# A change to a kernel

A Trainium2 kernel in Tile. Each change is traced through the code before it is run; then its result is given, and at the end why.

## The inputs

From the reference program:

~~~python
D_MODEL = 1024
BATCH = 1
SEQ = 2048
DEPTH = 1
DEC_BATCH = 1
DEC_SEQ = 256
PAST_LEN = 128
HEAD_DIM = 64
M_HEADS = 8
M_WIDTH = M_HEADS * HEAD_DIM
A_HEADS = 8
A_KV_HEADS = 2
A_WIDTH = A_HEADS * HEAD_DIM
KV_WIDTH = A_KV_HEADS * HEAD_DIM
MIX_WIDTH = M_WIDTH + A_WIDTH
N_GATES = 4 * M_HEADS
IN_COLS = 4 * M_WIDTH + N_GATES + A_WIDTH + 2 * KV_WIDTH
D_FF = 2816
CONV_W = 3
GRID_W = 64
CHUNK = 64
Q_BLOCK = 128
ROPE_THETA = 10000.0
EPS = 1e-6
kernel_name = "hybrid_mlstm_gqa_convffn_encoder"
_drawn_inputs = setup_inputs
def setup_inputs(seed: int = 0) -> dict:
    key = jax.random.key(seed)
    ks = jax.random.split(key, 20)
    nrm = jax.random.normal
    f32 = jnp.float32
    forget_bias = jnp.tile(jnp.linspace(3.0, 6.0, M_HEADS, dtype=f32), 2)
    b_gates = jnp.concatenate([
        0.1 * nrm(ks[0], (DEPTH, 2 * M_HEADS), f32),
        forget_bias[None] + 0.1 * nrm(ks[1], (DEPTH, 2 * M_HEADS), f32),
    ], axis=-1)
    conv_center = jnp.array([0.0, 1.0, 0.0], f32).reshape(1, 3, 1)
    return {
        "x_prompt": nrm(ks[2], (BATCH, SEQ, D_MODEL), f32),
        "x_sample": nrm(ks[3], (DEC_BATCH, DEC_SEQ, D_MODEL), f32),
        "w_in": nrm(ks[4], (DEPTH, D_MODEL, IN_COLS), f32) * D_MODEL ** -0.5,
        "b_gates": b_gates,
        "mh_norm_w": 1.0 + 0.05 * nrm(ks[5], (DEPTH, M_WIDTH), f32),
        "q_norm_w": 1.0 + 0.05 * nrm(ks[6], (DEPTH, HEAD_DIM), f32),
        "k_norm_w": 1.0 + 0.05 * nrm(ks[7], (DEPTH, HEAD_DIM), f32),
        "w_out": nrm(ks[8], (DEPTH, MIX_WIDTH, D_MODEL), f32) * MIX_WIDTH ** -0.5,
        "norm1_w": 1.0 + 0.05 * nrm(ks[9], (DEPTH, D_MODEL), f32),
        "norm2_w": 1.0 + 0.05 * nrm(ks[10], (DEPTH, D_MODEL), f32),
        "w_up": nrm(ks[11], (DEPTH, D_MODEL, 2 * D_FF), f32) * D_MODEL ** -0.5,
        "conv_w": conv_center + 0.3 * nrm(ks[12], (DEPTH, CONV_W, 2 * D_FF), f32),
        "conv_b": 0.01 * nrm(ks[13], (DEPTH, 2 * D_FF), f32),
        "w_down": nrm(ks[14], (DEPTH, D_FF, D_MODEL), f32) * D_FF ** -0.5,
        "final_norm_w": 1.0 + 0.05 * nrm(ks[15], (D_MODEL,), f32),
    }
def setup_inputs(seed=0):
    import zlib
    import numpy as np
    out = dict(_drawn_inputs(seed))
    spreads = {}
    factors = {'q_norm_w': 8.0, 'k_norm_w': 8.0, 'conv_b': 7.639, 'mh_norm_w': 3.215}
    for name, (base, spread) in spreads.items():
        noise = np.random.default_rng([zlib.crc32(name.encode()), seed]).standard_normal(out[name].shape)
        drawn = base * np.exp(spread * noise) if base else spread * noise
        out[name] = __import__('jax').numpy.asarray(drawn.astype(out[name].dtype))
    for name, factor in factors.items():
        out[name] = (out[name] * factor).astype(out[name].dtype)
    return out
~~~

## The kernel

This version passes the check below. Parts that the changes do not touch are left out, as marked.

~~~python
from contextlib import ExitStack
import numpy as np
import concourse.bass as bass
import concourse.tile as tile
from concourse import mybir
from concourse.masks import make_identity
F32 = mybir.dt.float32
F32R = mybir.dt.float32r
AF = mybir.ActivationFunctionType
ALU = mybir.AluOpType
AX = mybir.AxisListType
PSUM = bass.MemoryType.PSUM
DRAM = bass.MemoryType.DRAM
P = 128
D = 1024
NCC = D // P
T1, T2 = 2048, 256
T = T1 + T2
NT = T // P
NT1 = T1 // P
HD = 64
FF = 2816
NFC = FF // P
EPS = 1e-6
NEG = -1e30
ACOL = 2048
MPRI = 2000
STORE = "sync"
SCB = 4
MB = 2
MJ = 1
BLK = 768
BT = 256
# ... lines 34 to 40 stand in the diff
MXE = 4
LASTP = 3
OW3 = 3
OTB = 3
MXB = 8
LAGO = 2
AB = 3
NH = 386
NW = 2 * NH + 1
DT = (0, 2 * NH, 2 * NH + BLK, T)
APRI = 1000
WB = 8
RST = 512
QZB = 2
RWM = 4
S1B = 2
DMB = 3
KWB = 2
CSTEP = 1
# ... lines 60 to 68 stand in the diff
XB = 6
PLAG = 2
ZT = 3
SG = 3
RS = 2
TP = 4
V, G = "vector", "gpsimd"
P0 = ((V, G),) * 4
P1 = ((V, G),) * 7
LOP = ()
DLAG = 6
SEGS = ((0, NT1), (NT1, NT))
def f32(ap):
    return ap.bitcast(F32)
class Ctx:
    pass
def rstd_of(g, pool, ms, n, name):
    nc = g.nc
    r = pool.tile([P, n], F32, tag="rstd", name=name)
    nc.gpsimd.tensor_scalar(r, ms, EPS, None, ALU.add)
    nc.gpsimd.tensor_tensor(r, r, g.mhalf[:, 0:n], ALU.pow)
    return r
def split(g, hi, lo, src, r, col=None):
    nc = g.nc
    nc.sync.dma_start(r, src)
    nc.scalar.activation(hi, r, AF.Copy, scale=1.0 if col is None else col)
    if col is None:
        nc.vector.tensor_tensor(lo, r, f32(hi), ALU.subtract)
    else:
        nc.vector.scalar_tensor_tensor(lo, r, col, f32(hi), ALU.mult, ALU.subtract)
def load_split(g, hi, lo, src, pool, name, step, col=None, bufs=2):
    n = src.shape[-1]
    for k in range(0, n, step):
        r = pool.tile([P, step], F32, tag="raw", name=f"{name}_{k}", bufs=bufs)
        split(g, hi[:, k:k + step], lo[:, k:k + step], src[:, k:k + step], r, col)
def rstd_bc(g, sp, pp, sqs, n, ptag, name, bufs=1):
    nc = g.nc
    k = n // P
    ps = pp.tile([P, 512], F32, tag=ptag, name="rs_" + name, bufs=bufs)
    for t in range(k):
        for i, sq in enumerate(sqs):
            nc.tensor.matmul(ps[:, 504 + 2 * t:506 + 2 * t], sq[:, t * P:(t + 1) * P], g.ones, start=i == 0,
                             stop=i == len(sqs) - 1)
    r = sp.tile([P, 4], F32, tag="rcol", name="rcol_" + name)[:, 0:k]
    nc.vector.tensor_scalar(r, ps[:, 504:504 + 2 * k].rearrange("p (t o) -> p t o", o=2)[:, :, 0], EPS, None, ALU.add)
    nc.gpsimd.tensor_tensor(r, r, g.mhalf[:, 0:k], ALU.pow)
    for t in range(k):
        nc.tensor.matmul(ps[:, t * P:(t + 1) * P], r[:, t:t + 1].to_broadcast([P, P]), g.ident, start=True, stop=True)
    return ps[:, 0:n]
def phase_a(g, tc, sw, st_x, after_x, after_mm, after_pj):
    nc = g.nc
    with ExitStack() as st:
        sp = st.enter_context(tc.tile_pool(name="a_s", bufs=2, reuse_waits="tile"))
        cp = st.enter_context(tc.tile_pool(name="a_c", bufs=1, reuse_waits="tile"))
        pp = st.enter_context(tc.tile_pool(name="a_p", bufs=2, space=PSUM, reuse_waits="tile"))
        st_f = st.enter_context(ExitStack())
        wp = st_f.enter_context(tc.tile_pool(name="a_w", bufs=1, reuse_waits="tile"))
        sf = st_f.enter_context(tc.tile_pool(name="a_f", bufs=2, reuse_waits="tile"))
        st_j = st.enter_context(ExitStack())
        pj_ = st_j.enter_context(tc.tile_pool(name="a_j", bufs=2, space=PSUM, reuse_waits="tile"))
        sx = st_x.enter_context(tc.tile_pool(name="a_x", bufs=2, side="right", reuse_waits="tile"))
        pp.tile([P, 2, P], F32R, tag="pk", name="place_pk")
        qkw = cp.tile([P, 2, HD], F32, name="qkw")
        rot = cp.tile([P, 2, HD], F32, name="rot")
        tab = cp.tile([P, NT1, 2, 2, HD], F32, name="tab")
        bgb = cp.tile([P, 32], F32, name="bgb")
        gps = [cp.tile([P, 2, 64], F32, name=f"gp{k}") for k in range(3)]
        ws = [wp.tile([P, 2, 800], F32R, name=f"w_a{c}") for c in range(NCC)]
        nTs = {}
        order = list(range(NT1, NT)) + list(range(NT1))
        first = [sw.tile([P, D], F32, tag="w", name=f"first{k}", bufs=WB) for k in range(8)]
        xw = [first[k].rearrange("p (c t) -> p c t", c=NCC) for k in range(NX0)]
        def front(i):
            b, c0 = i // 2, (i % 2) * P
            nT = nTs[i] = sf.tile([P, NCC, 2, P], F32R, tag="nT", name=f"n1T{i}", bufs=3)
            n = order.index(i)
            x = xw[n] if n < NX0 else sx.tile([P, NCC, P], F32, tag="x", name=f"x{i}", bufs=3)
            nc.sync.dma_start(x, g.xT[b, :, :, c0:c0 + P])
            xq = sx.tile([P, NCC, P], F32, tag="xq", name=f"xq{i}", bufs=2)
            nc.scalar.activation(xq, x, AF.Square, scale=1.0 / 32.0)
            sq = sf.tile([P, P], F32, tag="sq", name=f"sq{i}")
            if n == 0:
                nc.vector.tensor_reduce(sq, xq.rearrange("p c t -> p t c"), AX.X, ALU.add)
            else:
                for k in (4, 2):
                    nc.gpsimd.tensor_tensor(xq[:, 0:k], xq[:, 0:k], xq[:, k:2 * k], ALU.add)
                nc.gpsimd.tensor_tensor(sq, xq[:, 0], xq[:, 1], ALU.add)
            r = rstd_bc(g, sf, pp if n else pj_, [sq], P, "rs" if n else "pj", f"a{i}", bufs=2)
            nc.vector.tensor_tensor(x, x, r.unsqueeze(1).to_broadcast([P, NCC, P]), ALU.mult)
            nc.scalar.activation(nT[:, :, 0, :], x, AF.Copy)
            nc.vector.tensor_tensor(nT[:, :, 1, :], x, f32(nT[:, :, 0, :]), ALU.subtract)
            g.st.dma_start(g.n1_d[b, :, :, :, c0:c0 + P], f32(nT))
        def weights(cs):
            for c in cs:
                r = first[NX0 + c] if NX0 + c < 8 else sx.tile([P, D], F32, tag="x", name=f"ra{c}", bufs=3)
                split(g, ws[c][:, 0, :], ws[c][:, 1, :], g.w_a[c], r[:, 0:800], g.n1w[:, c:c + 1])
        def tables():
            nc.sync.dma_start(bgb, g.b_gates.to_broadcast([P, 32]))
            for n in (slice(0, 4), slice(4, NT1)):
# ... lines 168 to 177 left out
            for t in (qkw, rot):
                nc.vector.tensor_scalar(t[:, 0, :], t[:, 0, :], 0.125, None, ALU.mult)
        def tables2(n):
            eng = nc.vector if n.start < TDVE else nc.gpsimd
            for a in (1, 0):
                for r, t in enumerate((qkw, rot)):
                    eng.tensor_tensor(tab[:, n, a, r, :], tab[:, n, 0, r, :],
                                            t[:, a:a + 1, :].to_broadcast([P, n.stop - n.start, HD]), ALU.mult)
        def mm(*tiles):
            pjs = [pj_.tile([P, 1024], F32, tag="pj", name=f"pj{i}", bufs=2) for i in tiles]
            cols = ((0, 512), (512, 800))
            if tiles[0] == order[0]:
                steps = [(t, z, c) for c in range(NCC) for t in range(len(tiles)) for z in cols]
            else:
                steps = [(0, z, c) for z in cols for c in range(NCC)]
            for t, (c0, c1), c in steps:
                for k, (a, b) in enumerate(((0, 0), (0, 1), (1, 0))):
                    nc.tensor.matmul(pjs[t][:, c0:c1], nTs[tiles[t]][:, c, a, :], ws[c][:, b, c0:c1],
                                     start=(c == 0 and k == 0), stop=(c == NCC - 1 and k == 2))
            for i in tiles:
                nTs.pop(i)
            return pjs
        def post1(i, pj):
            qk = sp.tile([P, 10, HD], F32, tag="qk", name=f"qk{i}")
            nc.scalar.activation(qk, pj[:, 0:640].rearrange("p (h d) -> p h d", d=HD), AF.Copy)
            v = sp.tile([P, 2, 2, HD], F32R, tag="v", name=f"v{i}", bufs=2)
            pv = pj[:, 640:768].rearrange("p (h d) -> p h d", d=HD)
            nc.scalar.activation(v[:, :, 0], pv, AF.Copy)
            nc.vector.tensor_tensor(v[:, :, 1], pv, f32(v[:, :, 0]), ALU.subtract)
            nc.scalar.dma_start(g.v_d[:, :, i].rearrange("g p a d -> p g a d"), f32(v))
            gt = g.gtm[:, i]
            nc.vector.tensor_tensor(gt, pj[:, 768:800].rearrange("p (a k) -> p a k", a=2),
                                    bgb.rearrange("p (a k) -> p a k", a=2), ALU.add)
            xh = sp.tile([P, 10, HD], F32, tag="xh", name=f"xh{i}", bufs=1)
            nc.scalar.activation(xh, qk, AF.Square, scale=0.125)
# ... lines 213 to 217 left out
            t1 = sp.tile([P, 10, HD], F32, tag="t1", name=f"t1_{i}")
            t2 = sp.tile([P, 10, HD], F32, tag="t2", name=f"t2_{i}", bufs=1)
# ... lines 220 to 238 left out
        def gates(i0, n):
            f = g.gtm[:, i0:i0 + n, 1, :]
            t4 = sp.tile([P, 4, 4, 16], F32, tag="t4", name=f"t4_{i0}", bufs=1)
# ... lines 242 to 298 left out
def gate_math(g, tc):
# ... lines 300 to 302 left out
    for (c0, c1) in SEGS:
# ... lines 304 to 307 left out
    with ExitStack() as st:
        sp = st.enter_context(tc.tile_pool(name="g_s", bufs=1, side="right", reuse_waits="tile"))
        pp = st.enter_context(tc.tile_pool(name="g_p", bufs=1, space=PSUM, side="right", reuse_waits="tile"))
# ... lines 311 to 319 left out
        end = (select("e_last", [[0, P]], -(P - 1), 1), select("e_first", [[0, P]], 0, -1))
# ... lines 321 to 338 left out
        nm = sp.tile([P, 2, NT, 8], F32, name="nm")
        nc.vector.tensor_tensor(nm, b.rearrange("p n b h -> p b n h"), mt, ALU.subtract)
        pe = []
        for d in range(2):
            pe.append(pp.tile([P, 2, NT, 8], F32, tag="pb" if d else "pt", name=f"pe{d}"))
# ... lines 344 to 348 left out
        for d in range(2):
            nc.vector.tensor_copy(nml[:, d], pe[d][:, 1])
            for (c0, c1) in SEGS:
                dst, src = (slice(c0 + 1, c1), slice(c0, c1 - 1))[::1 - 2 * d]
# ... lines 353 to 359 left out
        nc.scalar.activation(tok(3), mt, AF.Exp, scale=-1.0)
# ... lines 361 to 378 left out
def attention(g, tc, s1, s2, pp):
    nc = g.nc
    sp = s1
# ... lines 382 to 388 left out
    def load_kv(grp, k0, k1, after=None):
# ... lines 390 to 392 left out
        sp = s2 if n == NT1 else s1
# ... lines 394 to 439 left out
        s.nm = "%d_%d" % s.qs[0][0:2]
# ... lines 441 to 452 left out
    def maxstep(s):
        t, z0 = s.todo.pop(0)
        w = min(512, s.nk * P - z0 * 512)
        ps = pp.tile([P, 512], F32, tag="sc", name=f"px{s.nm}_{t}_{z0}")
# ... lines 457 to 469 left out
    def scores(s, kp):
# ... lines 471 to 473 left out
        for z in range(2):
            ps = pp.tile([P, 512], F32, tag="sc", name=f"ps{s.nm}_{kp}_{z}")
# ... lines 476 to 551 left out
def mlstm(g, tc, s1, sp, sw, sn, pj_, pm):
# ... lines 553 to 559 left out
    def weights(p):
# ... lines 561 to 568 left out
        for i in range(NT):
            s.C.append(sp.tile([P, 2, 65], F32, tag="C", name=f"C{p}_{i}", bufs=NT))
        for b in range(NB):
            s.kT.append(s1.tile([P, BT], F32, tag="kT", name=f"mkT{p}_{b}", bufs=NB))
            s.qb.append(s1.tile([P, 2, 2, P], F32, tag="qb", name=f"qb{p}_{b}", bufs=NB))
            s.va.append(s1.tile([P, 2, 2, 65], F32, tag="va", name=f"va{p}_{b}", bufs=NB))
# ... lines 575 to 581 left out
        nm = f"{s.p}_{b}"
# ... lines 583 to 605 left out
        nm = f"{s.p}_{b}"
# ... lines 607 to 636 left out
        nm = f"{s.p}_{b}"
# ... lines 638 to 648 left out
    def upd(s, i):
        nm = f"{s.p}_{i}"
        kw = s.kw.pop(i)
        pu = pm.tile([P, 2, 130], F32, tag="m", name="mu" + nm)
        lo, hi = SEGS[0] if i < NT1 else SEGS[1]
# ... lines 654 to 662 left out
        for (c0, c1) in SEGS:
# ... lines 664 to 669 left out
    def out_a(s, i):
        nm = f"{s.p}_{i}"
# ... lines 672 to 675 left out
        for d in range(2):
# ... lines 677 to 679 left out
            for h in range(2):
                nc.scalar.activation(o.dm[:, d, h], o.dm[:, d, h], AF.Exp,
                                     bias=tm[:, i, 0, d, 2 * s.p + h:2 * s.p + h + 1])
# ... lines 683 to 688 left out
    def out_b(s, i, o):
        nm = f"{s.p}_{i}"
# ... lines 691 to 701 left out
        o.s1 = sp.tile([P, 2, 2, 65], F32, tag="s1", name="s1" + nm, bufs=S1B)
        nc.vector.tensor_tensor(o.s1, pI.rearrange("p h d e -> p d h e"),
                                tm[:, i, 2, :, s.hs].unsqueeze(3).to_broadcast([P, 2, 2, 65]), ALU.mult)
    def out_c(s, i, o):
        nm = f"{s.p}_{i}"
        s1 = o.s1
# ... lines 708 to 727 left out
    def out_d(s, i, o):
        nm = f"{s.p}_{i}"
# ... lines 730 to 732 left out
        if s.p < LASTP:
            nc.scalar.activation(mx, pT, AF.Copy, scale=mhw[:, s.p:s.p + 1])
        else:
            nc.vector.tensor_tensor(mx, pT, s.og[i // 2][:, (i % 2) * P:(i % 2) * P + P], ALU.mult)
# ... lines 737 to 752 left out
    def out_steps(s):
        os_ = {}
        s.og = {}
        for i in range(NT + DLAG):
            if s.p == LASTP and i % 2 == 0 and i < NT:
                proj_qo(s, i // 2)
            if DLAG <= i:
                with tc.high_priority(offset=MPRI):
                    out_d(s, i - DLAG, os_.pop(i - DLAG))
# ... lines 762 to 772 left out
    for p in range(4):
        with tc.high_priority(offset=MPRI):
            recur(s)
        outs = out_steps(s)
        if p < 3:
            s2 = weights(p + 1)
            ps = proj_steps(s2)
            for _ in range(4):
                yield next(outs)
            while True:
                a, b = next(outs, None), next(ps, None)
                if a is None and b is None:
# ... lines 785 to 787 left out
        else:
            yield from outs
def phase_c(g, sn, sp, pp, wps):
# ... lines 791 to 793 left out
    def weights(c):
        wo.append([wps[c // 4].tile([P, 2, 512], F32R, tag="w", name=f"wo{c}_{k}", bufs=WB) for k in range(2)])
        for k, w in enumerate(wo[c]):
            t = sp.tile([P, 512], F32, tag="x", name=f"ro{c}_{k}", bufs=CX)
            split(g, w[:, 0, :], w[:, 1, :], g.w_out[0, c * P:c * P + P, 512 * k:512 * k + 512], t)
    def loads(b):
        mx = []
        x = [sp.tile([P, 2, BT], F32, tag="x", name=f"cx{b}_{z}", bufs=CX) for z in range(4)]
        for z in range(4):
            for o in range(2):
                c = 2 * z + o
                if b % 2:
                    m = sp.tile([P, 2, BT], F32R, tag="mx", name=f"cmx{b}_{c}", bufs=MXB)
                else:
                    m = sn.tile([P, 2, BT], F32R, tag="nT", name=f"cmx{b}_{c}", bufs=NTB)
                nc.sync.dma_start(f32(m[:, 1]), g.mix_d[b, :, c])
                nc.scalar.activation(m[:, 0], f32(m[:, 1]), AF.Copy)
                nc.vector.tensor_tensor(m[:, 1], f32(m[:, 1]), f32(m[:, 0]), ALU.subtract)
                mx.append(m)
# ... lines 813 to 815 left out
    def mm(b, z, mx):
        po = pp.tile([P, 2, BT], F32, tag="po", name=f"po{b}_{z}")
        for o in range(2):
            n = slice(((2 * z + o) % 4) * P, ((2 * z + o) % 4 + 1) * P)
            for c in range(NCC):
                for k, (a, h) in enumerate(((0, 0), (0, 1), (1, 0))):
                    nc.tensor.matmul(po[:, o], wo[c][z // 2][:, a, n], mx[c][:, h, :],
                                     start=(c == 0 and k == 0), stop=(c == NCC - 1 and k == 2))
        return po
    def post(b, z, x, po, acc):
        nc.vector.tensor_tensor(x[z], po, x[z], ALU.add)
        g.st.dma_start(g.x1_d[b, :, 2 * z:2 * z + 2], x[z])
        q = acc if z == 0 else sp.tile([P, 2, BT], F32, tag="sq", name=f"csq{b}_{z}", bufs=1)
        nc.scalar.activation(q, x[z], AF.Square, scale=1.0 / 32.0)
        if z:
            nc.gpsimd.tensor_tensor(acc, acc, q, ALU.add)
    def tail(b, x, acc):
        nc.gpsimd.tensor_tensor(acc[:, 0], acc[:, 0], acc[:, 1], ALU.add)
        r = rstd_bc(g, sp, pp, [acc[:, 0]], BT, "r", f"c{b}")
        for z in range(4):
            for o in range(2):
                nc.vector.scalar_tensor_tensor(x[z][:, o], x[z][:, o], g.n2w[:, 2 * z + o:2 * z + o + 1],
                                               r, ALU.mult, ALU.mult)
            g.st.dma_start(g.n2_d[:, 2 * z:2 * z + 2, b * BT:(b + 1) * BT], x[z])
        g.normed.add(b)
    for c in range(NCC):
        weights(c)
        if c % WSTEP == WSTEP - 1:
            yield None
    prev = None
    for b in range(NB):
        yield 2 * b
        x, mx = loads(b)
        for z in range(4):
            po = mm(b, z, mx)
            if z == 0:
                if prev is not None:
                    tail(*prev)
                acc = sp.tile([P, 2, BT], F32, tag="acc", name=f"cacc{b}", bufs=1)
            post(b, z, x, po, acc)
            if z < 3:
                yield None
        prev = (b, x, acc)
# ... lines 859 to 864 stand in the diff
    nc = g.nc
    n = (DT[b + 1] - DT[b]) // 2
    if k[0] == "t":
        i, h = SUMS[k]
        src = g.n2t_d[b, i, :, :, h]
    else:
        t = DT[b] + n * (int(k[1]) - 1)
        src = g.n2_d[:, NCC // 2 * (int(k[0]) - 1):, t:t + n]
    for z in range(0, NCC // 2, 2):
        hi, lo = (ops[k][:, z:z + 2, a, 0:n] for a in range(2))
        nc.sync.dma_start(f32(lo), src[:, z:z + 2, 0:n])
        nc.scalar.activation(hi, f32(lo), AF.Copy)
        getattr(nc, engs[z // 2]).tensor_tensor(lo, f32(lo), f32(hi), ALU.subtract)
SUMS = {"t1": (0, 0), "t3": (0, 1), "t4": (1, 0), "t2": (1, 1)}
def n2_sums(g, pool, b, c, engs=("gpsimd",) * 4):
    nc = g.nc
    n = (DT[b + 1] - DT[b]) // 2
    rs = []
    for k in range(2):
        r = pool.tile([P, D], F32, tag="raw", name=f"rn{b}_{c}_{k}", bufs=RW)[:, 0:2 * n].rearrange("p (h t) -> p h t", h=2)
        nc.sync.dma_start(r, g.n2_d[:, c + NCC // 2 * k, DT[b]:DT[b + 1]].rearrange("p (h t) -> p h t", h=2))
        rs.append(r)
    (b11, b12), (b21, b22) = ((r[:, 0], r[:, 1]) for r in rs)
    for eng, (o, p, q) in zip(engs, ((b11, b12, b11), (b12, b22, b12), (b22, b22, b11), (b21, b21, b22))):
# ... lines 889 to 922 stand in the diff
            nc.scalar.activation(o, p, AF.Copy)
        def add(o, p, q):
# ... lines 925 to 1098 stand in the diff
    g.nc = nc
    g.st = getattr(nc, STORE)
    g.__dict__.update(aps)
    with ExitStack() as st:
        dp = st.enter_context(tc.tile_pool(name="dram", bufs=1, space=DRAM))
        kp = st.enter_context(tc.tile_pool(name="konst", bufs=1))
        def pool(stack, name, **kw):
            return stack.enter_context(tc.tile_pool(name=name, reuse_waits="tile", **kw))
        def dram(name, shape):
            setattr(g, name, dp.tile(shape, F32, name=name))
        dram("n1_d", [NB, P, NCC, 2, BT])
        dram("n2_d", [P, NCC, T])
# ... lines 1111 to 1116 stand in the diff
        dram("nm_d", [NT, 16, P])
        dram("og_d", [4, NB, P, 2, P])
        g.ident = kp.tile([P, P], F32, name="ident")
        make_identity(nc, g.ident)
        g.identr = kp.tile([P, P], F32R, name="identr")
        nc.vector.tensor_copy(g.identr, g.ident)
        g.mhalf = kp.tile([P, 16], F32, name="mhalf")
        nc.gpsimd.memset(g.mhalf, -0.5)
        g.ones = kp.tile([P, 2], F32, name="ones")
        nc.gpsimd.memset(g.ones, 1.0)
        nw = kp.tile([P, 3, NCC], F32, name="nw")
        nc.sync.dma_start(nw, g.norms)
        g.n1w, g.n2w, g.fw = (nw[:, k] for k in range(3))
        s_wo = st.enter_context(ExitStack())
        with ExitStack() as s2:
            ab = pool(s2, "ab", bufs=1)
            g.tm = ab.tile([P, NT, 4, 2, 8], F32, name="tm")
            g.dec = ab.tile([P, 4, 2, NT], F32, name="dec")
            sw = pool(s_wo, "m_w", bufs=1, side="right")
            g.raw = pool(s_wo, "m_r", bufs=2, side="right")
            s_m = s2.enter_context(ExitStack())
            with ExitStack() as s3:
                rp = pool(s3, "rowp", bufs=1)
                g.rows = rp.tile([40, 2, T], F32, name="rows")
                g.gtm = rp.tile([P, NT, 2, 16], F32, name="gtm")
                def after_x():
                    g.sn = pool(s_wo, "m_n", bufs=1, side="right")
                def after_mm():
                    g.sm = pool(s_m, "m_s", bufs=2, side="right")
                def after_pj():
                    g.pj = pool(s_m, "m_j", bufs=MJ, space=PSUM, side="right")
                phase_a(g, tc, sw, s3.enter_context(ExitStack()), after_x, after_mm, after_pj)
                gate_math(g, tc)
            sm2 = pool(s_m, "m_o", bufs=2, side="right")
            pm = pool(s_m, "m_p", bufs=MB, space=PSUM, side="right")
            sk = pool(s2, "b_k", bufs=1)
            sa = pool(s2, "b_s", bufs=2)
            pa = pool(s2, "b_p", bufs=SCB, space=PSUM)
            def after_m():
# ... lines 1156 to 1158 left out
                pc = pool(s_wo, "c_p", bufs=2, space=PSUM, side="right")
                return phase_c(g, g.sn, sc, pc, (sw, swo))
            rest = run_both(g, tc, attention(g, tc, sa, sk, pa), mlstm(g, tc, g.sm, sm2, sw, g.sn, g.pj, pm), after_m)
        with ExitStack() as s2:
            s1 = pool(s2, "d_1", bufs=2)
            pd = pool(s2, "d_u", bufs=2, space=PSUM)
            ops = n2_ops(s1, 0, EARLY)
            todo = [lambda c=c: n2_sums(g, s1, 0, c) for c in range(NCC // 2)]
            todo[TP:TP] = [lambda k=k: n2_load(g, ops, 0, k) for k in EARLY[:2]]
            todo += [lambda: n2_load(g, ops, 0, EARLY[2])]
            for _ in rest:
                if todo and g.normed >= {t // BT for t in range(DT[1])}:
# ... lines 1171 to 1175 left out
            first = [up_start(g, s1, pd, ops, 0, NFC)]
            g.c_end()
            s_wo.close()
            phase_d(g, tc, s1, pd, ops, first)
        for n in list(aps):
            if n.startswith("dbg_"):
                nc.sync.dma_start(aps[n], getattr(g, n[4:])[:])
def run_both(g, tc, a, m, after_m):
    na = 32 * (8 * 2.2 + 1) + 4 * 3.2
    nm = (NT * 6 + 1) + 2 * (NT * 8.7 + 4) + (NT * 5.7 + 4) + NT * OW3
# ... lines 1186 to 1188 left out
    while da is not None or dm is not None:
        if dm is not None and (da is None or dm * na < LEAD * da * nm):
            s = next(m, None)
            dm = None if s is None else dm + s
            if dm is None:
                c = after_m()
                tile_c = next(c)
        else:
            for _ in range(CSTEP):
                if c is not None and (tile_c is None or tile_c in g.mixed):
                    tile_c = next(c, NT)
            if c is not None and APRI:
# ... lines 1201 to 1204 left out
            da = None if s is None else da + s
    return c
def rope_table():
    row = np.repeat(np.arange(T1 // 64, dtype=np.float32), 64)
    col = np.tile(np.arange(64, dtype=np.float32), T1 // 64)
# ... lines 1210 to 1214 left out
_OUTS = [("yT", (NCC, P, T))]
def layout(inputs):
    x = np.concatenate([inputs["x_prompt"][0], inputs["x_sample"][0]], axis=0)
    w_in = inputs["w_in"][0]
    def col(v):
        return v.reshape(-1, P).T
    w_m = w_in[:, :ACOL].reshape(NCC, P, 4, 4, P).transpose(3, 0, 1, 2, 4)
    w_m = np.concatenate([w_m[:LASTP], w_m[LASTP:][:, :, :, [1, 2, 0, 3]]], axis=0)
    arrays = {
        "xT": x.reshape(NB, BT, NCC, P).transpose(0, 3, 2, 1),
        "w_a": np.concatenate([w_in[:, ACOL + 32:ACOL + 800], w_in[:, ACOL:ACOL + 32]], axis=1).reshape(NCC, P, 800),
        "w_m": w_m.reshape(4, NCC, P, 512),
        "w_up": inputs["w_up"][0].reshape(NCC, P, 2 * NFC, P).transpose(2, 1, 0, 3),
        "conv": np.stack([col(inputs["conv_w"][0, k]) for k in range(3)] + [col(inputs["conv_b"][0])], axis=1),
# ... lines 1229 to 1232 left out
    for n in ("b_gates", "q_norm_w", "k_norm_w", "w_out", "w_down"):
# ... lines 1234 to 1250 left out
~~~

## The check

Each version is built for the chip and then run in the instruction-level simulator with its race detector on. The run must end, and the outputs must be finite and agree with the reference within bounds. A version can fail by a data race, a semaphore race, a deadlock, NaN or inf, wrong values, a read of memory that it has not written, or a refusal by the build. The simulator fills memory that was never written with NaN and refuses most reads of bytes that still belong to an earlier tile. Tile gives a tile its slot at its first write; tiles of one tag take their slots in the order in which the code first writes them, while other ready work may be reordered; a deadlock over slots is found when the kernel is built. The race detector takes semaphore waits and drains, with what follows from them, as order. Queue order serves between TensorE's matmuls and transposes, except in the row-tile case below; on another engine it does not order a compute instruction's write after an earlier compute instruction's read, whatever the distance. It also counts as data races, when nothing orders them, two engines on one PSUM bank and 32-partition quadrant, reads included; two matmuls from different row tiles of one tiling mode into one bank and quadrant; and two Pool instructions in which different Q7 cores both read or both write the same 16 partitions, the cores being counted from each operand's start partition. A wait on an engine's compute instruction covers its earlier compute instructions. Most reads of SBUF or PSUM bytes last written under another tensor's name are refused, padding included.

## Change 1, to the kernel above

~~~diff
--- before.py
+++ after.py
@@ -34,7 +34,7 @@
 NB = T // BT
 NTB = 8
 CX = 8
-WU = 5
+WU = 6
 NX0 = 2
 NPC = 1
 WSTEP = 2
@@ -60,9 +60,9 @@
 TDVE = 6
 LEAD = 1.3
 WD = 4
-YB = 3
+YB = 4
 UB = 3
-RW = 4
+RW = 5
 PO = 4
 PB = 4
 PEB = 3
@@ -859,6 +859,14 @@
     g.c_end = lambda: tail(*prev)
 OPS = ("11", "21", "t2", "t1", "t3", "22", "t4")
 EARLY, LATE = OPS[:3], OPS[3:]
+ND = T // BLK
+NG = NFC // 2
+TMB = 3
+ACB = 2
+TWICE = EARLY[:2]
+SQB = 4
+WSD = ("t2", "t3", "t1", "22")
+DOPS = ("11", "21", "22", "t1", "t2", "t3", "t4")
 def n2_ops(pool, b, which):
     return {k: pool.tile([P, NCC // 2, 2, NH], F32R, tag="n" + k, name=f"n{k}_{b}", bufs=1) for k in which}
 def n2_load(g, ops, b, k, engs=("vector", "vector")):
@@ -889,34 +897,54 @@
         getattr(nc, eng).tensor_tensor(o, p, q, ALU.subtract)
     for k in range(2):
         g.st.dma_start(g.n2t_d[b, k, :, c, :, 0:n], rs[k])
+def w_sums(g, s1, a11, a12, a21, a22, dst, nm):
+    nc = g.nc
+    t1, t2, t4 = (s1.tile([P, D // 2], F32, tag="tmp", name=f"tw{k}_{nm}", bufs=TMB) for k in (1, 2, 4))
+    for k, o, p, q, op in ((2, t1, a21, a22, ALU.add), (0, t2, t1, a11, ALU.subtract),
+                           (1, a21, a11, a21, ALU.subtract), (3, t4, a12, t2, ALU.subtract)):
+        nc.gpsimd.tensor_tensor(o, p, q, op)
+        g.st.dma_start(dst[:, k], o)
+    return {"t1": t1, "t2": t2, "t3": a21, "22": t4}
+def split_w(g, s1, src, nm):
+    nc = g.nc
+    w = s1.tile([P, 2, NCC // 2, P], F32R, tag="wu", name="wu" + nm, bufs=WU)
+    hi, lo = (w[:, a].rearrange("p c n -> p (c n)") for a in range(2))
+    nc.scalar.activation(hi, src, AF.Copy)
+    nc.vector.tensor_tensor(lo, src, f32(hi), ALU.subtract)
+    return w
 def up_start(g, s1, ps, ops, b, jj):
     nc = g.nc
     n = (DT[b + 1] - DT[b]) // 2
     nm = f"{b}_{jj}"
-    r1, r2 = (s1.tile([P, D], F32, tag="raw", name=f"ru{b}_{jj + k}", bufs=RW) for k in range(2))
+    h = D // 2
+    def raw(k):
+        return s1.tile([P, D], F32, tag="raw", name=f"ru{k}_{nm}", bufs=RW)
+    r1, r2 = raw(1), raw(2)
     nc.sync.dma_start(r1, g.w_up[jj].rearrange("p c n -> p (c n)"))
-    nc.sync.dma_start(r2, g.w_up[jj + 1].rearrange("p c n -> p (c n)"))
-    h = D // 2
-    a11, a12, a21, a22 = r1[:, 0:h], r1[:, h:D], r2[:, 0:h], r2[:, h:D]
-    t1, t2, t4 = (s1.tile([P, h], F32, tag="tmp", name=f"tw{k}_{nm}", bufs=3) for k in (1, 2, 4))
+    wsrc = {"11": r1[:, 0:h], "21": r1[:, h:D], "t4": r2[:, h:D]}
+    dst = g.wsu_d[jj // 2]
+    if b:
+        r3, r4 = raw(3), s1.tile([P, h], F32, tag="tmp", name=f"ru4_{nm}", bufs=TMB)
+        nc.sync.dma_start(r3, dst[:, 0:2].rearrange("p k n -> p (k n)"))
+        nc.sync.dma_start(r2[:, 0:h], dst[:, 2])
+        nc.sync.dma_start(r4, dst[:, 3])
+        nc.sync.dma_start(r2[:, h:D], g.w_up[jj + 1, :, NCC // 2:NCC].rearrange("p c n -> p (c n)"))
+        wsrc.update({"t2": r3[:, 0:h], "t3": r3[:, h:D], "t1": r2[:, 0:h], "22": r4})
+    else:
+        nc.sync.dma_start(r2, g.w_up[jj + 1].rearrange("p c n -> p (c n)"))
     def bank(k):
         return ps.tile([P, 512], F32, tag="p", name=f"p{k}_{nm}", bufs=PB)[:, 0:n]
-    def mul(p, k, src, add=False):
-        w = s1.tile([P, 2, NCC // 2, P], F32R, tag="wu", name=f"wu{k}_{nm}", bufs=WU)
-        hi, lo = (w[:, a].rearrange("p c n -> p (c n)") for a in range(2))
-        nc.scalar.activation(hi, src, AF.Copy)
-        nc.vector.tensor_tensor(lo, src, f32(hi), ALU.subtract)
+    def mul(p, k, add=False):
+        w = split_w(g, s1, wsrc[k], f"{k}_{nm}")
         for c in range(NCC // 2):
             for i, (aa, bb) in enumerate(((0, 0), (0, 1), (1, 0))):
                 nc.tensor.matmul(p, w[:, aa, c, :], ops[k][:, c, bb, 0:n], start=c == 0 and i == 0 and not add,
                                  stop=c == NCC // 2 - 1 and i == 2, skip_group_check=add)
     p1, p2 = bank("a"), bank("b")
-    mul(p1, "11", a11)
-    mul(p2, "21", a12)
-    nc.gpsimd.tensor_tensor(t1, a21, a22, ALU.add)
-    nc.gpsimd.tensor_tensor(t2, t1, a11, ALU.subtract)
-    nc.gpsimd.tensor_tensor(a21, a11, a21, ALU.subtract)
-    nc.gpsimd.tensor_tensor(t4, a12, t2, ALU.subtract)
+    mul(p1, "11")
+    mul(p2, "21")
+    if not b:
+        wsrc.update(w_sums(g, s1, r1[:, 0:h], r1[:, h:D], r2[:, 0:h], r2[:, h:D], dst, nm))
     def rest(u1, u2):
         u11, u12, u21, u22 = u1[:, 0:n], u1[:, n:2 * n], u2[:, 0:n], u2[:, n:2 * n]
         def copy(o, p):
@@ -925,174 +953,201 @@
             nc.vector.tensor_tensor(o, p, q, ALU.add)
         copy(u11, p1)
         add(u11, p2, u11)
-        mul(p1, "t2", t2, True)
+        mul(p1, "t2", True)
         copy(u12, p1)
         p3 = bank("c")
-        mul(p3, "t1", t1)
+        mul(p3, "t1")
         copy(u21, p3)
-        mul(p1, "t3", a21, True)
+        mul(p1, "t3", True)
         copy(u22, p1)
         add(u22, u22, u21)
-        mul(p3, "22", t4, True)
+        mul(p3, "22", True)
         add(u12, p3, u12)
-        mul(p1, "t4", a22, True)
+        mul(p1, "t4", True)
         copy(u21, p1)
     return rest
+def n2_block(g, s1, sl, sa, b):
+    ops = {}
+    for k, e in zip(OPS, P1):
+        ops.update(n2_ops(sa if b == 1 and k in TWICE else s1 if k in EARLY else sl, b, [k]))
+        n2_load(g, ops, b, k, engs=e)
+    return ops
 def phase_d(g, tc, s1, pd, ops, first):
     nc = g.nc
-    ND = T // BLK
+    with ExitStack() as st:
+        sl = st.enter_context(tc.tile_pool(name="d_l", bufs=1, reuse_waits="tile"))
+        pp = st.enter_context(tc.tile_pool(name="d_p", bufs=2, space=PSUM, reuse_waits="tile"))
+        with ExitStack() as su:
+            up_phase(g, tc, su, s1, sl, (pd, pp), ops, first)
+        down_phase(g, tc, st, s1, sl, (pp, pd))
+def up_phase(g, tc, st, s1, sl, banks, ops, first):
+    nc = g.nc
+    sa = st.enter_context(tc.tile_pool(name="d_a", bufs=1, reuse_waits="tile"))
+    sp = st.enter_context(tc.tile_pool(name="d_s", bufs=2, reuse_waits="tile"))
+    late = n2_ops(sl, 0, LATE)
+    for k, e in zip(LATE, P0):
+        n2_load(g, late, 0, k, engs=e)
+    ops.update(late)
+    cw = sa.tile([P, 4, 2 * NFC], F32, name="cw")
+    nc.sync.dma_start(cw, g.conv)
+    NC = NW - BLK
+    carry = sa.tile([P, 2 * NFC, NC], F32, name="carry")
+    turn = [0]
+    H = BLK // 2
+    def up(b, j):
+        rest = first.pop() if first else up_start(g, s1, banks[turn[0] % 2], ops, b, j)
+        turn[0] += 1
+        us = [sp.tile([P, NW], F32, tag="u", name=f"u{b}_{j + k}", bufs=UB) for k in range(2)]
+        o = NC if b else 1
+        nn = DT[b + 1] - DT[b]
+        rest(*(u[:, o:o + nn] for u in us))
+        return us
+    def conv(b, jj, u, y):
+        if b:
+            nc.scalar.activation(u[:, 0:NC], carry[:, jj, :], AF.Copy)
+        if b < ND - 1:
+            nc.scalar.activation(carry[:, jj, :], u[:, BLK:NW], AF.Copy)
+        nc.scalar.activation(y, u[:, 1:1 + BLK], AF.Identity, scale=cw[:, 1, jj:jj + 1], bias=cw[:, 3, jj:jj + 1])
+        cut = T1 - b * BLK
+        if cut < BLK:
+            yc = sp.tile([P, 2], F32, tag="yc", name=f"yc{b}_{jj}", bufs=2)
+            nc.scalar.activation(yc, y[:, cut - 1:cut + 1], AF.Copy)
+        for k, (s, e) in ((0, (0 if b else 1, BLK)), (2, (0, BLK if b < ND - 1 else BLK - 1))):
+            nc.vector.scalar_tensor_tensor(y[:, s:e], u[:, s + k:e + k], cw[:, k, jj:jj + 1], y[:, s:e],
+                                           ALU.mult, ALU.add)
+        if cut < BLK:
+            for t, k in ((cut - 1, 0), (cut, 2)):
+                nc.scalar.activation(y[:, t:t + 1], u[:, t + k:t + k + 1], AF.Identity,
+                                     scale=cw[:, k, jj:jj + 1], bias=yc[:, t - cut + 1:t - cut + 2])
+    def act_ops(b, gi, ya):
+        for k, src in (("11", ya[:, 0, 0]), ("21", ya[:, 1, 0]), ("22", ya[:, 1, 1])):
+            g.st.dma_start(g.act_d[b, DOPS.index(k), :, gi], src)
+        ts = sa.tile([P, 4, H], F32, tag="ts", name=f"ts{b}_{gi}", bufs=1)
+        b11, b12, b21, b22 = (ya[:, k, z] for k in range(2) for z in range(2))
+        t1, t2, t3, t4 = (ts[:, k] for k in range(4))
+        for o, p, q in ((t1, b12, b11), (t2, b22, t1), (t3, b22, b12), (t4, b21, t2)):
+            nc.gpsimd.tensor_tensor(o, p, q, ALU.subtract)
+        g.st.dma_start(g.act_d[b, 3:7, :, gi].rearrange("k p n -> p k n"), ts)
+    for b in range(ND):
+        if b:
+            ops = n2_block(g, s1, sl, sa, b)
+        for gi in range(NG):
+            j = 2 * gi
+            if b < ND - 1 and SG <= gi < SG + NCC // 2:
+                n2_sums(g, s1, b + 1, gi - SG)
+            if b == 1:
+                r = [s1.tile([P, D], F32, tag="raw", name=f"rd{gi}_{k}", bufs=RW) for k in range(2)]
+                for k in range(2):
+                    nc.sync.dma_start(r[k], g.w_down[0, (j + k) * P:(j + k + 1) * P, :])
+                h = D // 2
+                w_sums(g, s1, r[0][:, 0:h], r[1][:, 0:h], r[0][:, h:D], r[1][:, h:D],
+                       g.wsd_d[:, :, gi].rearrange("k p n -> p k n"), f"d{gi}")
+            yg = sa.tile([P, 2, 2, H], F32, tag="y", name=f"yg{b}_{j}", bufs=YB)
+            ya = sa.tile([P, 2, 2, H], F32, tag="y", name=f"ya{b}_{j}", bufs=YB)
+            for y, jj in ((yg, j + NFC), (ya, j)):
+                us = up(b, jj)
+                for k in range(2):
+                    yk = y[:, k].rearrange("p z n -> p (z n)")
+                    conv(b, jj + k, us[k], yk)
+                    if y is yg:
+                        nc.scalar.activation(yk, yk, AF.Silu)
+                    else:
+                        nc.vector.tensor_tensor(yk, yk, yg[:, k].rearrange("p z n -> p (z n)"), ALU.mult)
+            act_ops(b, gi, ya)
+def down_phase(g, tc, st, s1, sl, banks):
+    nc = g.nc
+    sp = st.enter_context(tc.tile_pool(name="e_s", bufs=2, reuse_waits="tile"))
     KB = BLK // BT
-    groups = [list(range(j, j + 2)) for j in range(0, NFC, 2)]
-    with ExitStack() as st:
-        sa = st.enter_context(tc.tile_pool(name="d_a", bufs=1, reuse_waits="tile"))
-        sl = st.enter_context(tc.tile_pool(name="d_l", bufs=1, reuse_waits="tile"))
-        sp = st.enter_context(tc.tile_pool(name="d_s", bufs=2, reuse_waits="tile"))
-        pp = st.enter_context(tc.tile_pool(name="d_p", bufs=2, space=PSUM, reuse_waits="tile"))
-        def acc_tiles(b):
-            return [sa.tile([P, KB, BT], F32, tag=f"acc{c}", name=f"acc{b}_{c}", bufs=1) for c in range(NCC)]
-        acc0 = acc_tiles(0)
-        late = n2_ops(sl, 0, LATE)
-        for k, e in zip(LATE, P0):
-            n2_load(g, late, 0, k, engs=e)
-        ops.update(late)
-        cp = st.enter_context(tc.tile_pool(name="d_c", bufs=1, reuse_waits="tile"))
-        cw = cp.tile([P, 4, 2 * NFC], F32, name="cw")
-        nc.sync.dma_start(cw, g.conv)
-        NC = NW - BLK
-        carry = cp.tile([P, 2 * NFC, NC], F32, name="carry")
-        for b in range(ND):
-            nn = DT[b + 1] - DT[b]
-            if b:
-                ops = n2_ops(s1, b, EARLY)
-                ops.update(n2_ops(sl, b, LATE))
-                for k, e in zip(OPS, P1):
-                    n2_load(g, ops, b, k, engs=e)
-            accs = []
-            for c, a in enumerate(acc_tiles(b) if b else acc0):
-                nc.sync.dma_start(a, g.x1_d[KB * b:KB * b + KB, :, c].rearrange("k p t -> p k t"))
-                accs.append(a.rearrange("p k t -> p (k t)"))
-            def up(j):
-                rest = first.pop() if first else up_start(g, s1, pd, ops, b, j)
-                us = [sp.tile([P, NW], F32, tag="u", name=f"u{b}_{j + k}", bufs=UB) for k in range(2)]
-                o = NC if b else 1
-                rest(*(u[:, o:o + nn] for u in us))
-                return [conv(j + k, u) for k, u in enumerate(us)]
-            def conv(jj, u):
-                if b:
-                    nc.scalar.activation(u[:, 0:NC], carry[:, jj, :], AF.Copy)
-                if b < ND - 1:
-                    nc.scalar.activation(carry[:, jj, :], u[:, BLK:NW], AF.Copy)
-                y = sa.tile([P, BLK], F32, tag="y", name=f"y{b}_{jj}", bufs=YB)
-                nc.scalar.activation(y, u[:, 1:1 + BLK], AF.Identity, scale=cw[:, 1, jj:jj + 1], bias=cw[:, 3, jj:jj + 1])
-                cut = T1 - b * BLK
-                if cut < BLK:
-                    yc = sp.tile([P, 2], F32, tag="yc", name=f"yc{b}_{jj}", bufs=2)
-                    nc.scalar.activation(yc, y[:, cut - 1:cut + 1], AF.Copy)
-                for k, (s, e) in ((0, (0 if b else 1, BLK)), (2, (0, BLK if b < ND - 1 else BLK - 1))):
-                    nc.vector.scalar_tensor_tensor(y[:, s:e], u[:, s + k:e + k], cw[:, k, jj:jj + 1], y[:, s:e],
-                                                   ALU.mult, ALU.add)
-                if cut < BLK:
-                    for t, k in ((cut - 1, 0), (cut, 2)):
-                        nc.scalar.activation(y[:, t:t + 1], u[:, t + k:t + k + 1], AF.Identity,
-                                             scale=cw[:, k, jj:jj + 1], bias=yc[:, t - cut + 1:t - cut + 2])
-                return y
-            def finish(z0, z1):
-                end = b == ND - 1
-                if not end:
-                    sq = sa.tile([P, 4, BLK // 2], F32, tag="act", name=f"dsq{b}_{z0}", bufs=AB)
-                sm = sp.tile([P, BLK // 2], F32, tag="sm", name=f"sm{b}_{z0}", bufs=1)[:, 0:z1 - z0]
-                sms = [sm]
-                for c in range(NCC):
-                    a = accs[c][:, z0:z1]
-                    if c == 0:
-                        q = sm
-                    elif end:
-                        q = sa.tile([P, BLK], F32, tag="y", name=f"dsq{b}_{z0}_{c}", bufs=YB)[:, 0:z1 - z0]
-                    else:
-                        q = sq[:, c % 4, 0:z1 - z0]
-                    nc.scalar.activation(q, a, AF.Square, scale=1.0 / 32.0)
-                    if c < NCC - RS or not end:
-                        if c:
-                            nc.gpsimd.tensor_tensor(sm, sm, q, ALU.add)
-                    else:
-                        sms.append(q)
-                    nc.scalar.activation(a, a, AF.Copy, scale=g.fw[:, c:c + 1])
-                r = rstd_bc(g, sp, pd if end else pp, sms, z1 - z0, "p" if end else "po", f"d{b}_{z0}", bufs=PB if end else PO)
-                def out(c):
-                    a = accs[c][:, z0:z1]
-                    nc.vector.tensor_tensor(a, a, r, ALU.mult)
-                    g.st.dma_start(g.yT[c, :, b * BLK + z0:b * BLK + z1], a)
-                return [lambda c=c: out(c) for c in range(NCC)]
-            def down(nm, acts, wds, order, fin=False):
-                for (c, z0, z1) in order:
-                    po = pp.tile([P, 512], F32, tag="po", name=f"pd{b}_{nm}_{c}_{z0}", bufs=PO)[:, 0:z1 - z0]
-                    for j in range(len(acts)):
-                        for k, (aa, bb) in enumerate(((0, 0), (0, 1), (1, 0))):
-                            nc.tensor.matmul(po, wds[j][c // 4][:, aa, c % 4 * P:(c % 4 + 1) * P], acts[j][:, bb, z0:z1],
-                                             start=(j == 0 and k == 0), stop=(j == len(acts) - 1 and k == 2))
-                    nc.vector.tensor_tensor(accs[c][:, z0:z1], po, accs[c][:, z0:z1], ALU.add)
-                    end = b == ND - 1 and z1 == BLK
-                    if outs and c >= LAGO and not end:
-                        outs.pop(0)()
-                    if fin and c == NCC - 1:
-                        if end:
-                            outs.extend(finish(z0, z1))
-                        else:
-                            while outs:
-                                outs.pop(0)()
-                            outs.extend(finish(z0, z1))
-                        if b < ND - 1 or z1 == BLK:
-                            while outs:
-                                outs.pop(0)()
-            def cols(n, cmajor=False):
-                zs = [(BLK * z // n, BLK * (z + 1) // n) for z in range(n)]
-                return [(c, *z) for c in range(NCC) for z in zs] if cmajor else [(c, *z) for z in zs for c in range(NCC)]
-            outs = []
-            pend = None
-            for gi, gr in enumerate(groups):
-                acts, wds = [], []
-                last = gi == len(groups) - 1 and b == ND - 1
-                if b < ND - 1 and SG <= gi < SG + NCC // 2:
-                    n2_sums(g, s1, b + 1, gi - SG)
-                ygs = up(gr[0] + NFC)
-                for y in ygs:
-                    nc.scalar.activation(y, y, AF.Silu)
-                yas = up(gr[0])
-                def spare(k):
-                    return n2_ops(s1, ND, [k])[k].rearrange("p c a n -> p (c a n)")
-                for k, j in enumerate(gr):
-                    nc.vector.tensor_tensor(yas[k], yas[k], ygs[k], ALU.mult)
-                    if last and k:
-                        act = spare(EARLY[2])[:, 0:2 * BLK].rearrange("p (a t) -> p a t", a=2)
-                    else:
-                        act = sa.tile([P, 2, BLK], F32R, tag="act", name=f"act{b}_{j}", bufs=AB)
-                    nc.scalar.activation(act[:, 0, :], yas[k], AF.Copy)
-                    nc.vector.tensor_tensor(act[:, 1, :], yas[k], f32(act[:, 0, :]), ALU.subtract)
-                    acts.append(act)
-                    r = s1.tile([P, D], F32, tag="raw", name=f"rd{b}_{j}", bufs=RW)
-                    nc.sync.dma_start(r, g.w_down[0, j * P:(j + 1) * P, :])
-                    if last:
-                        w = spare(EARLY[k])[:, 0:2 * D].rearrange("p (z a n) -> p z a n", z=2, a=2)
-                    wd = []
-                    for z in range(2):
-                        wd.append(w[:, z] if last else sp.tile([P, 2, D // 2], F32R, tag="wd", name=f"wd{b}_{j}_{z}", bufs=WD))
-                        nc.scalar.activation(wd[z][:, 0], r[:, z * 512:(z + 1) * 512], AF.Copy)
-                        nc.vector.tensor_tensor(wd[z][:, 1], r[:, z * 512:(z + 1) * 512], f32(wd[z][:, 0]), ALU.subtract)
-                    wds.append(wd)
-                if last:
-                    o = cols(3)
-                    down(gi - 1, pend[0], pend[1], o[0:ZT * NCC])
-                    for z in range(ZT):
-                        down(gi, acts, wds, o[z * NCC:(z + 1) * NCC], True)
-                    if ZT < 3:
-                        down(gi, pend[0] + acts, pend[1] + wds, o[ZT * NCC:], True)
-                    pend = None
-                else:
-                    if pend is not None:
-                        down(gi - 1, *pend, cols(2, True))
-                    pend = (acts, wds)
-            if pend is not None:
-                down(gi, *pend, cols(2), True)
+    H = BLK // 2
+    hd = D // 2
+    Z = (slice(0, H), slice(H, BLK))
+    turn = [0]
+    def act_tile(b, k, g0, g1):
+        key = OPS[turn[0] % len(OPS)]
+        t = n2_ops(s1 if key in EARLY else sl, ND + turn[0], [key])[key]
+        turn[0] += 1
+        src = g.act_d[b, DOPS.index(k)]
+        for z in range(0, g1 - g0, 2):
+            m = min(2, g1 - g0 - z)
+            hi, lo = (t[:, z:z + m, a, 0:H] for a in range(2))
+            nc.sync.dma_start(f32(lo), src[:, g0 + z:g0 + z + m])
+            nc.scalar.activation(hi, f32(lo), AF.Copy)
+            nc.vector.tensor_tensor(lo, f32(lo), f32(hi), ALU.subtract)
+        return t
+    def wts(b, k, g0, g1):
+        r = s1.tile([P, 2, hd], F32, tag="raw", name=f"re{b}_{k}_{g0}", bufs=RW)[:, 0:g1 - g0]
+        if k in WSD:
+            nc.sync.dma_start(r, g.wsd_d[WSD.index(k), :, g0:g1])
+        else:
+            c0, j0 = {"11": (0, 0), "21": (0, 1), "t4": (hd, 1)}[k]
+            src = g.w_down[0].rearrange("(q two p) n -> two p q n", two=2, p=P)
+            nc.sync.dma_start(r, src[j0, :, g0:g1, c0:c0 + hd])
+        return [split_w(g, s1, r[:, i], f"e{b}_{k}_{g0 + i}") for i in range(g1 - g0)]
+    def square(accs, b, c, z, sms, end):
+        a = accs[c][:, Z[z]]
+        first = not sms
+        q = sp.tile([P, H], F32, tag=f"sm{z}" if first else "sq", name=f"sq{b}_{c}_{z}", bufs=1 if first else SQB)
+        nc.scalar.activation(q, a, AF.Square, scale=1.0 / 32.0)
+        if first or end:
+            sms.append(q)
+        else:
+            nc.gpsimd.tensor_tensor(sms[0], sms[0], q, ALU.add)
+        nc.scalar.activation(a, a, AF.Copy, scale=g.fw[:, c:c + 1])
+    def finish(accs, b, z, sms, bank):
+        r = rstd_bc(g, sp, bank, sms, H, "p", f"d{b}_{z}", bufs=4)
+        def out(c):
+            a = accs[c][:, Z[z]]
+            nc.vector.tensor_tensor(a, a, r, ALU.mult)
+            g.st.dma_start(g.yT[c, :, b * BLK + z * H:b * BLK + (z + 1) * H], a)
+        for c in range(NCC):
+            out(c)
+    HALF = NCC // 2
+    for b in range(ND):
+        accs = []
+        for c in range(NCC):
+            a = sp.tile([P, KB, BT], F32, tag=f"acc{c}", name=f"acc{b}_{c}", bufs=ACB)
+            nc.sync.dma_start(a, g.x1_d[KB * b:KB * b + KB, :, c].rearrange("k p t -> p k t"))
+            accs.append(a.rearrange("p k t -> p (k t)"))
+        one, two = banks[b % 2], banks[1 - b % 2]
+        sms = ([], [])
+        def newbanks(pool, nm):
+            return [pool.tile([P, 512], F32, tag="p", name=f"p{nm}{b}_{c}", bufs=4)[:, 0:H] for c in range(HALF)]
+        def add(ps, c0, z, fin):
+            for c in range(HALF):
+                a = accs[c0 + c][:, Z[z]]
+                nc.vector.tensor_tensor(a, ps[c], a, ALU.add)
+                if fin:
+                    square(accs, b, c0 + c, z, sms[z], b == ND - 1 and c0 == HALF and z == 0)
+        def mul(ps, k, more):
+            for g0, g1 in ((0, 4), (4, 8), (8, NG)):
+                t = act_tile(b, k, g0, g1)
+                for z in range(g0, g1, 2):
+                    for i, w in enumerate(wts(b, k, z, min(z + 2, g1))):
+                        gi = z + i
+                        for c in range(HALF):
+                            for m, (aa, bb) in enumerate(((0, 0), (0, 1), (1, 0))):
+                                nc.tensor.matmul(ps[c], w[:, aa, c, :], t[:, gi - g0, bb, 0:H],
+                                                 start=gi == 0 and m == 0 and not more,
+                                                 stop=gi == NG - 1 and m == 2, skip_group_check=more)
+        p1 = newbanks(one, "f")
+        mul(p1, "11", False)
+        add(p1, 0, 0, False)
+        p2 = newbanks(two, "g")
+        mul(p2, "21", False)
+        add(p2, 0, 0, True)
+        mul(p1, "t2", True)
+        add(p1, 0, 1, False)
+        p3 = newbanks(two, "h")
+        mul(p3, "t1", False)
+        add(p3, HALF, 1, False)
+        mul(p1, "t3", True)
+        add(p1, HALF, 1, True)
+        mul(p3, "22", True)
+        add(p3, 0, 1, True)
+        finish(accs, b, 1, sms[1], two)
+        mul(p1, "t4", True)
+        add(p1, HALF, 0, True)
+        finish(accs, b, 0, sms[0], one)
 def body(tc, aps, phases="abcd"):
     nc = tc.nc
     g = Ctx()
@@ -1111,6 +1166,9 @@
         dram("n2t_d", [len(DT) - 1, 2, P, NCC // 2, 2, NH])
         dram("mix_d", [NB, P, NCC, BT])
         dram("x1_d", [NB, P, NCC, BT])
+        dram("wsu_d", [NFC, P, 4, D // 2])
+        dram("wsd_d", [4, P, NG, D // 2])
+        dram("act_d", [ND, 7, P, NG, BLK // 2])
         dram("q_d", [8, NT, P, P])
         dram("k_d", [2, P, T])
         dram("v_d", [2, P, NT, 2, HD])
~~~

### Trace

1. Hunks in order.
- Constants: WU 5→6, YB 3→4, RW 4→5. New ND=3, NG=11, TMB, ACB, SQB, and the orders WSD and DOPS.
- `w_sums`, `split_w`: weight sums on Pool (tag "tmp"), stored to DRAM; hi/lo split into tag "wu".
- `up_start`: block 0 computes and stores sums in `wsu_d`, later blocks reload them (tags "raw", "tmp").
- `n2_block`, `up_phase`: tags "y", "ts", "u"; PSUM alternates `pd`/`pp`; activations go to `act_d`.
- `down_phase`: seven-product multiply with tags "acc", "sm0", "sm1", "sq" and four "p" banks per pool.
- `body`: three DRAM tiles.

2. Does the reload match the store? `w_sums` stores t1 at k=2, t2 at 0, t3 (in `a21`) at 1, t4 at 3. For b>0, `r3` takes `dst[:, 0:2]` as t2 and t3, `r2[:, 0:h]` takes `dst[:, 2]` as t1, and `r4` takes `dst[:, 3]` as "22". The "t4" source `r2[:, h:D]` is loaded from `w_up[jj + 1, :, 4:8]`, which is a22. jj runs over even values 0..42, so `jj // 2` is 0..21 within NFC=22, and block 0 writes all of them, jj=22 through `first`. All reads have writers.

3. Does the in-place `a21 = a11 - a21` spoil an operand? t1 reads a21 first, and no later line reads the old a21. The store and the "t3" split both read the new value, and Tile orders them by tracked accesses. All Pool operands are SBUF and span 128 partitions from 0.

4. Slots in `up_start`. For b=1 a group first holds two "raw" (plus two more in `n2_sums` groups), but each is finished by lines before the next allocation. `up_start` holds three raw of five and one tmp of three. In block 0 it holds two raw and three tmp until `rest`. `first` holds `r2` and the three tmp across `phase_d`'s opening, where the late `n2_load` calls use neither tag; its `rest` is popped before any other `up_start`. No cyclic need arises.

5. "u" has three slots. One `up` holds two, and both `conv` calls precede the next `up`. "y" has four: `yg` and `ya` per group leave room for the next group.

6. Up values: b=0 writes u[1:773], b=1 u[5:773], and b=2 u[5:769]. The largest read at b=2 is `u[:, 2:769]`; u[0:5] comes from `carry`, written from u[768:773]. Nothing unwritten is read.

7. Is the down algebra right? K is split by even/odd chunk, so a11=r0[0:h], a12=r1[0:h], a21=r0[h:D], a22=r1[h:D], as the `w_sums` call gives. `wts` direct blocks are "11" (0,0), "21" (0,1) = a12, and "t4" (hd,1) = a22. WSD = (t2,t3,t1,22) equals store order 0..3.
Activation sums are b12−b11, b22−t1, b22−b12, b21−t2, the same as in `n2_sums`. DOPS 3:7 is t1..t4, as `ts` is laid out.

8. Outputs by region (column half, token half): (0,0) gets 11+21; (0,1) gets 11+t2 and then t1+22; (1,1) gets t1 and then 11+t2+t3; (1,0) gets 11+t2+t3+t4. These equal the u11, u12, u22, u21 sums of `rest`. `fin` is True on the last addition to each region, so `a` is scaled by `fw` only when complete.

9. PSUM: `pd` and `pp` hold four "p" banks each, eight in all. The four of `p1` stay in `one`; `p2` fills `two` and ends before `p3`. `finish` for z=1 uses `two` after `add(p3, 0, 1, True)`, and z=0 uses `one` after the last add. Block b+1 swaps pools. Each `ps[c]` owns a bank; `start` at gi=0, m=0 clears only that bank and every one of the 384 columns is then written, so later `start=False` products accumulate, as the Trainium skill states for the has_written bits. Reads between products are synchronised by Tile.

10. `rstd_bc` with n=384: k=3, columns 504..509, broadcast into 0..383. At b=2, z=0 the list is `sm0` plus four "sq" tiles, and SQB=4 holds exactly these; the earlier sq tiles were already consumed.

11. Activation tiles: groups of 4, 4, 3 fit `[P, 4, 2, NH]`, and H=384 ≤ 386. The last weight call is (10,11), one slice. Reads touch only written columns. `act_d` and `wsd_d` are written for all gi 0..10 before `down_phase`.

12. Space, up phase. `s1`: 3×12352 + 5×4096 + 3×2048 + 6×4096 = 88256. `sl` is 49408. `sa`: 24704 + 704 + 880 + 6144 + 24576 = 57008. `sp` is about 9.4 KB and konst about 1.2 KB. The sum is near 205300 of about 212800 bytes. The down phase uses about 197300.

13. Space while `s_wo` is still open. `m_w` 32768, `m_n` 16384, a second weight pool 32768 if it is separate, and phase C tiles 16384+16384+2048+2048 plus a small rcol. With `s1` and konst this is about 208300, before `m_r`. Two 2 KiB slots (the `load_split` default) give about 212400, which fits by some 0.5 KiB. Four slots, which `RWM = 4` might mean, would give about 216500 and overflow. The lines that size `m_r` and open `swo` are left out, so this stays open.

14. Pool order: `sa` and `sp` close before "e_s" opens, `sl` and `pp` stay, and `s_wo.close()` precedes `pp`. Stack order holds.

15. Weighing: layouts, algebra, banks and slots close on printed lines. The riskiest new access is the continued accumulation in `p1`, closed by `start=gi == 0 and m == 0 and not more`. The remaining doubt is the build's space total while phase C is open, which would show as a refusal. The forecast is that the version passes.

Verdict before the run: it passes the check (chance of passing: 76 in 100).

### Result

The version passed the check. It also gave the right result on a Trainium2 chip.

## Why change 1 passed

A near version deadlocked:

~~~text
DeadlockException: Deadlock detected!
Tile sq2_6_0_37835 (needed by I-37836, InstActivation from kernel.py::1089) is waiting for a slot of tag 'sq' of pool 'e_s' (bufs=2); all of that tag's slots are held by sq2_4_0_37827, sq2_5_0_37831.
If the tiles on a line above must be live at the same time, raise bufs= for their tag or give some of them another tag.
  line 1303, in kernel: with tile.TileContext(nc, schedule_with_timeline_sim=True) as tc:
~~~

From that version to this one:

~~~diff
--- before.py
+++ after.py
@@ -35,5 +35,5 @@
 NTB = 8
 CX = 8
-WU = 5
+WU = 6
 NX0 = 2
 NPC = 1
@@ -63,5 +63,5 @@
 YB = 4
 UB = 3
-RW = 4
+RW = 5
 PO = 4
 PB = 4
@@ -79,11 +79,4 @@
 DLAG = 6
 SEGS = ((0, NT1), (NT1, NT))
-ND = T // BLK
-NG = NFC // 2
-TMB = 3
-ACB = 1
-SQB = 2
-WSD = ("t2", "t3", "t1", "22")
-DOPS = ("11", "21", "22", "t1", "t2", "t3", "t4")
 def f32(ap):
     return ap.bitcast(F32)
@@ -867,4 +860,12 @@
 OPS = ("11", "21", "t2", "t1", "t3", "22", "t4")
 EARLY, LATE = OPS[:3], OPS[3:]
+ND = T // BLK
+NG = NFC // 2
+TMB = 3
+ACB = 2
+TWICE = EARLY[:2]
+SQB = 4
+WSD = ("t2", "t3", "t1", "22")
+DOPS = ("11", "21", "22", "t1", "t2", "t3", "t4")
 def n2_ops(pool, b, which):
     return {k: pool.tile([P, NCC // 2, 2, NH], F32R, tag="n" + k, name=f"n{k}_{b}", bufs=1) for k in which}
@@ -966,8 +967,8 @@
         copy(u21, p1)
     return rest
-def n2_block(g, s1, sl, b):
+def n2_block(g, s1, sl, sa, b):
     ops = {}
     for k, e in zip(OPS, P1):
-        ops.update(n2_ops(s1 if k in EARLY else sl, b, [k]))
+        ops.update(n2_ops(sa if b == 1 and k in TWICE else s1 if k in EARLY else sl, b, [k]))
         n2_load(g, ops, b, k, engs=e)
     return ops
@@ -1023,5 +1024,5 @@
             g.st.dma_start(g.act_d[b, DOPS.index(k), :, gi], src)
         ts = sa.tile([P, 4, H], F32, tag="ts", name=f"ts{b}_{gi}", bufs=1)
-        (b11, b12), (b21, b22) = ((ya[:, k, z] for z in range(2)) for k in range(2))
+        b11, b12, b21, b22 = (ya[:, k, z] for k in range(2) for z in range(2))
         t1, t2, t3, t4 = (ts[:, k] for k in range(4))
         for o, p, q in ((t1, b12, b11), (t2, b22, t1), (t3, b22, b12), (t4, b21, t2)):
@@ -1030,5 +1031,5 @@
     for b in range(ND):
         if b:
-            ops = n2_block(g, s1, sl, b)
+            ops = n2_block(g, s1, sl, sa, b)
         for gi in range(NG):
             j = 2 * gi
~~~

The easiest place to break is the last block's z=0 sum of squares. `square(...)` gets end=True only for b=2, c0=4, z=0. There `sms.append(q)` keeps each "sq" tile alive until `rstd_bc`, whose matmuls run over all of `sqs` for each of three t. The list holds `sm0` plus c=4, 5, 6, 7: four tiles of tag "sq" live together. `SQB = 4` gives exactly four slots. In every other call that takes a tag "sq" tile, q is added into `sms[0]` on Pool and its slot comes free; the first call of each z takes "sm0" or "sm1" instead.

The near version had `SQB = 2`. Its message names sq2_6_0 waiting while sq2_4_0 and sq2_5_0 hold both slots. Their last readers are the matmuls of `finish`, and each t's chain also needs sq2_6_0, so the slots can never come free. The rule is in the message (tiles live at once need slots) and the count is in the code.

The near version also built b11..b22 with nested generators. Both inner ones are made before either is read, so both see k=1, and b11, b12 would be `ya[:, 1, ...]`: likely wrong values, not run. The flat unpacking `for k in range(2) for z in range(2)` takes each slice with its own k.

The trace in hindsight. Step 10 decided it: it counted `sm0` plus four live "sq" tiles against `SQB=4`, which is the place of the near version's deadlock. Step 15 ranked the continued `p1` accumulation as the riskiest access, though the near run broke on the slots of step 10. Step 7 takes the activation sums correctly but passes over the unpacking that gives b11 to b22. Step 13 rested on left-out lines: the size of `m_r` and the opening of `swo` were guesses, with about 212400 of about 212800 bytes in its two-slot case. The pass settles that the build found room, but does not confirm that guessed total.

To carry over. When tiles of one tag are collected in a list and read together later, count the most that are live at once on the exceptional branch, here the last block's, and compare that with the tag's bufs.
